# A change to a kernel

A Trainium2 kernel in raw Bass. Each change is traced through the code before it is run; then its result is given, and at the end why.

## The inputs

From the reference program:

~~~python
D_MODEL = 1024
BATCH = 1
SEQ = 512
DEPTH = 2
N_MIXERS = 2
EPS = 1e-6
ATTN_HEADS = 16
ATTN_KV_HEADS = 4
ATTN_HEAD_DIM = D_MODEL // ATTN_HEADS
ATTN_GROUP = ATTN_HEADS // ATTN_KV_HEADS
WINDOW = 128
BLOCK = 128
ROPE_THETA = 500000.0
ROPE_DIM = ATTN_HEAD_DIM // 4
Q_W = ATTN_HEADS * ATTN_HEAD_DIM
KV_W = ATTN_KV_HEADS * ATTN_HEAD_DIM
MEM_LEN = 256
MEM_HEADS = 4
MEM_HEAD_DIM = 128
MEM_W = MEM_HEADS * MEM_HEAD_DIM
LRU_WIDTH = D_MODEL
LRU_BLOCKS = 8
LRU_BLOCK_DIM = LRU_WIDTH // LRU_BLOCKS
LRU_C = 8.0
CONV_WIDTH = 4
CONV_LEFT = (CONV_WIDTH - 1) // 2
ATTN_IN_W = Q_W + 2 * KV_W + MEM_W
LRU_IN_W = 2 * LRU_WIDTH + MEM_W
MIX_OUT_W = Q_W + MEM_W
D_FF = 4 * D_MODEL
NEG = -1e30
GRID_W = 64
WIN_H_MAX = 8
WIN_W = 16
COL_BLOCK = 16
COL_SLAB = 32
NA_HEADS = 8
NA_HEAD_DIM = 64
NA_WIDTH = NA_HEADS * NA_HEAD_DIM
GLA_HEADS = 4
GLA_DK = 64
GLA_DV = 128
GLA_QK_WIDTH = GLA_HEADS * GLA_DK
GLA_V_WIDTH = GLA_HEADS * GLA_DV
GLA_GATE_RANK = 16
GLA_TAU = 16.0
def setup_inputs(seed=0):
    out = dict(first_inputs(seed))
    for name, value in second_inputs(seed + 1).items():
        if name != "x":
            out[name + "_2"] = value
    return out
def setup_inputs(seed=0):
    import zlib
    import numpy as np
    out = dict(_drawn_inputs(seed))
    spreads = {}
    factors = {'mem_norm': 7.019,
     'attn_sinks': 8.0,
     'lru_ba': 36.867,
     'lru_bx': 8.0,
     'ffn1_norm_2': 4.528,
     'na_rpb_2': 3.245,
     'na_gain_2': 16.299,
     'gla_gain_2': 27.004,
     'ffn2_norm_2': 6.389,
     'b_gate_f_2': 2.939,
     'b_gate_b_2': 2.746}
    for name, (base, spread) in spreads.items():
        noise = np.random.default_rng([zlib.crc32(name.encode()), seed]).standard_normal(out[name].shape)
        drawn = base * np.exp(spread * noise) if base else spread * noise
        out[name] = __import__('jax').numpy.asarray(drawn.astype(out[name].dtype))
    for name, factor in factors.items():
        out[name] = (out[name] * factor).astype(out[name].dtype)
    return out
~~~

## The kernel

This version passes the check below. Parts that the changes do not touch are left out, as marked.

~~~python
import itertools
import math
import numpy as np
import concourse.bass as bass
from concourse import mybir
F32 = mybir.dt.float32
F32R = mybir.dt.float32r
I32 = mybir.dt.int32
U8 = mybir.dt.uint8
ALU = mybir.AluOpType
ACT = mybir.ActivationFunctionType
AX_X = mybir.AxisListType.X
P = 128
D = 1024
DT = D // P
S = 512
SB = S // P
MEM = 256
DEPTH = 2
# ... lines 20 to 22 left out
WIN_HEADS, WIN_KV, WIN_GROUP, WIN_D = 16, 4, 4, 64
MEM_HEADS, MEM_D = 4, 128
CONV = 4
ROWS, COLS = 8, 64
CB = 16
SLAB_C = 32
NCB = COLS // CB
NA_HEADS, NA_D = 8, 64
GLA_HEADS, GLA_DK, GLA_DV = 4, 64, 128
GLA_TAU = 16.0
NEG = -1e30
SLAB_T = 16
BANK = 512
VEC = {}
_n = 0
for _name, _w in (("mem_norm", DT), ("norm", 12 * DT), ("conv_w", DT * CONV), ("conv_b", DT), ("ba", 2 * DT),
                  ("bx", 2 * DT), ("lam", 2 * DT), ("b_gate", DEPTH * 4), ("gla_gain", DEPTH), ("na_gain", DEPTH * 4),
                  ("sinks", WIN_HEADS), ("inv_freq", 1)):
    VEC[_name] = _n
    _n += _w
NVEC = _n
NA_OFF = [int(np.clip(j * CB - 8, 0, COLS - SLAB_C)) - j * CB for j in range(NCB)]
BW = SLAB_C + 16
RPB_W = 64
NEAR_ORDER = (0, 2, 1, 3)
LEVELS = [64, 32, 16, 8, 4, 2, 1]
class Phase:
    def __init__(self, name, kind, slabs, tiles, blocks, layer=None, group=None, norm=None, next_norm=None, src=None,
                 alpha=None, last=False, tile0=0):
        self.name, self.kind, self.slabs, self.tiles, self.blocks = name, kind, slabs, tiles, blocks
        self.ktiles = tiles // blocks
        self.layer, self.group, self.src, self.alpha, self.tile0 = layer, group, src, alpha, tile0
        self.norm = norm
        self.next_norm = next_norm
        self.last = last
def plan():
    ph = []
    norm = 0
    for l in range(DEPTH):
        if l == 0:
            ph.append(Phase("in1_0", "proj", 8, 16, 2, norm=norm, layer=0))
            for m in range(DEPTH):
                ph.append(Phase(f"memk{m}", "memory", 2, 16, 2, layer=m))
                ph.append(Phase(f"memv{m}", "memory", 2, 16, 1, layer=m))
            ph.append(Phase("out1_0", "resid", 8, 12, 1, src="mix", alpha=1.0, last=True, next_norm=norm + 1, layer=0))
        else:
            ph.append(Phase("in1_1", "mixer", 10, 16, 2, norm=norm, layer=1))
            ph.append(Phase("out1_1", "mixer", 6, 16, 4, alpha=1.0, last=True, next_norm=norm + 1, layer=1))
        norm += 1
        for h in range(2):
            ph.append(Phase(f"up1_{l}_{h}", "relu2", 8, 16, 2, norm=norm, group=h))
            ph.append(Phase(f"down1_{l}_{h}", "resid", 8, 16, 1, src="hid", alpha=1.0, last=h == 1,
                            next_norm=norm + 1 + (l == DEPTH - 1)))
        norm += 1
    norm += 1
    for l in range(DEPTH):
        for f in range(2):
            for h, n in enumerate((12, 10)):
                ph.append(Phase(f"up2_{l}_{f}_{h}", "swiglu", n, 16, 2, norm=norm, group=h))
                ph.append(Phase(f"down2_{l}_{f}_{h}", "resid", 8, n, 1, src="hid", alpha=0.5, last=h == 1,
                                next_norm=norm + 1))
            norm += 1
            if f == 0:
                ph.append(Phase(f"in2_{l}", "gated", 12, 16, 2, norm=norm, layer=2 + l))
                ph.append(Phase(f"out2_{l}", "resid", 4, 16, 4, src="mix", alpha=1.0, last=True, next_norm=norm + 1,
                                layer=2 + l))
                norm += 1
    at = dict(slab=0, hid=0, swi=0)
    for p in ph:
        p.at = dict(at)
        at["slab"] += p.slabs
        if p.kind == "relu2":
            at["hid"] += p.slabs * p.blocks
        if p.kind == "swiglu":
            at["hid"] += p.slabs
            at["swi"] += p.slabs
    return ph, at
PHASES, TOTAL = plan()
for _p, _next in zip(PHASES, PHASES[1:] + [None]):
# ... lines 102 to 107 stand in the diff
MEM_SLAB = BY_NAME["memk0"].at["slab"]
MEM_SLABS = 8
IN_TILES = (10, 8, 0, 2, 4, 6, 12, 14)
GATED_TILES = (12, 13, 14, 15, 8, 9, 10, 11, 16, 17, 18, 19, 0, 1, 4, 5, 20, 21, 22, 23, 2, 3, 6, 7)
NEAR_BLOCKS = ((16, 17), (18, 19)) + ((),) * 6
NEAR_OUT = ((), (), (0,), (1,), (2,), (3,), (4,), (5,))
ROPE_TILES = (8, 9, 0, 1, 2, 3, 4, 5, 6, 7)
MEM_UNITS = (0, 3, 7, 8, 11, 12, 15, 16)
MEM_SPLITS = {0: 2, 3: 3, 8: 4, 11: 6, 12: 7, 16: 8, 17: 9}
MEM_AHEAD = {11: 5}
OUT_FILL = {17: (0, 0, 4), 18: (0, 4, 8), 19: (1, 0, 4)}
STEPS = [256, 128] + LEVELS
NSTEP = len(STEPS)
PRODUCTS = [(None, None), (0, 0), (0, 1)] + [(s, None) for s in range(1, NSTEP)]
NPROD = len(PRODUCTS)
LAST_OF = [max(j for j, (t, _) in enumerate(PRODUCTS) if t == s) for s in range(NSTEP)]
SUB = 64
CODES = 32
GLINK = 2
SPREAD = (4, 5, 2, 3)
def level_bank(j, half):
    return 2 * ((2 * j + half + 2 * (j == NPROD - 1)) % 3)
def level_products(H, d):
    if H <= 64:
        return [(b * P, b * P, b * P, P) for b in range(SB)]
    if H == 128:
        return [((2 * d + m) * P, (2 * m + d) * P, (2 * m + 1 - d) * P, P) for d in range(2) for m in range(2)]
    return [(m * 256, (m + 2 * d) * P, (2 - 2 * d) * P, 256) for m in range(2)]
def program(nc, a, out):
    def sem(name):
        return nc.alloc_semaphore(name)
    base = 16512
    KB = 1024
    def at(name, shape, dt, off):
        return nc.alloc_sbuf_tensor_at(name, [P] + shape, dt, offset=base + off)
    o_x, o_xg, o_raw, o_spl, o_mem, o_big, o_const = (0, 16 * KB, 48 * KB, 64 * KB, 96 * KB, 112 * KB, 192 * KB)
    x = at("x", [DT, S], F32, o_x)
    xg_hi = at("xg_hi", [DT, S], F32R, o_xg)
    xg_lo = at("xg_lo", [DT, S], F32R, o_xg + 16 * KB)
    w_raw = at("w_raw", [2, SLAB_T * P], F32, o_raw)
    w_hi = at("w_hi", [2, SLAB_T * P], F32R, o_spl)
    w_lo = at("w_lo", [2, SLAB_T * P], F32R, o_spl + 16 * KB)
    eps_ones = at("eps_ones", [P], F32, o_mem)
    mk = [at(f"mk{l}", [MEM_HEADS, MEM], F32, o_mem + 8 * l * KB) for l in range(DEPTH)]
    mv = [at(f"mv{l}", [MEM // P, MEM_HEADS * MEM_D], F32, o_mem + (8 * l + 4) * KB) for l in range(DEPTH)]
    wg_lru = at("wg_lru", [4, 4 * P], F32, o_mem)
    hid_hi = at("hid_hi", [16, S], F32R, o_big)
    hid_lo = at("hid_lo", [16, S], F32R, o_big + 32 * KB)
    mem_raw = at("mem_raw", [DT, MEM], F32, o_big + 56 * KB)
    mem_hi = at("mem_hi", [DT, MEM], F32R, o_big + 48 * KB)
    mem_lo = at("mem_lo", [DT, MEM], F32R, o_big + 72 * KB)
    mem_sq = at("mem_sq", [DT, MEM], F32, o_big + 64 * KB)
    x_sq = at("x_sq", [DT, S], F32, o_big + 64 * KB)
    proj = at("proj", [24, S], F32, o_big)
    mixA_hi = at("mixA_hi", [12, S], F32R, o_big + 32 * KB)
    mixA_lo = at("mixA_lo", [12, S], F32R, o_big + 56 * KB)
    mixL_hi = at("mixL_hi", [DT, S], F32R, o_big)
    mixL_lo = at("mixL_lo", [DT, S], F32R, o_big + 16 * KB)
    mixM_hi = at("mixM_hi", [4, S], F32R, o_big + 32 * KB)
    mixM_lo = at("mixM_lo", [4, S], F32R, o_big + 40 * KB)
    mixN_hi = at("mixN_hi", [4, S], F32R, o_big + 72 * KB)
    mixN_lo = at("mixN_lo", [NCB, 8, P], F32R, o_big + 16 * KB)
    mixG_hi = at("mixG_hi", [4, S], F32R, o_big)
    mixG_lo = at("mixG_lo", [4, S], F32R, o_big + 40 * KB)
    rope_cos = at("rope_cos", [S], F32, o_big + 32 * KB)
    rope_sin = at("rope_sin", [S], F32, o_big + 34 * KB)
    rope_pos = at("rope_pos", [S], I32, o_big + 36 * KB)
    rope_ang = at("rope_ang", [S], F32, o_big + 38 * KB)
    rope_k = at("rope_k", [S], F32, o_big + 40 * KB)
    rope_r = at("rope_r", [2, S], F32, o_big + 42 * KB)
    vtok_w = at("vtok_w", [SB, WIN_KV * WIN_D], F32, o_big + 20 * KB)
    sc = at("sc", [2, 4, 384], F32, o_xg)
    pt = at("pt", [2, 3, BANK], F32, o_xg + 12 * KB)
    sc_first = [at("sc_first0", [4, 256], F32, o_big + 62 * KB), at("sc_first1", [4, 384], F32, o_big + 66 * KB)]
    sc_m = at("sc_m", [2, 2, 256], F32, o_xg)
    pt_m = at("pt_m", [2, 2, 2, P], F32, o_xg + 4 * KB)
    att = at("att", [GLA_HEADS, SB * SB, P], F32, o_big)
    dec = at("dec", [3, 2, 2, S], F32, o_big + 32 * KB)
    gqk = at("gqk", [4, S], F32, o_big + 56 * KB)
    nv = at("nv", [4, S], F32, o_big + 64 * KB)
    nq = at("nq", [4, S], F32, o_big + 72 * KB)
    vtok_g = at("vtok_g", [SB, GLA_HEADS * GLA_DV], F32, o_big + 32 * KB)
    gy = at("gy", [2, 2, S], F32, o_big + 40 * KB)
    gl = at("gl", [2, 2, S], F32, o_big + 48 * KB)
    gfin = at("gfin", [GLA_HEADS, S], F32, o_big + 40 * KB)
    gsq = at("gsq", [GLA_HEADS, S], F32, o_big + 48 * KB)
    vgat = at("vgat", [NCB, 4, 256], F32, o_big)
    o_all = at("o_all", [NCB, BANK], F32, o_big + 8 * KB)
    vtok_n = at("vtok_n", [NCB, 2, BANK], F32, o_big + 16 * KB)
    pt_n = at("pt_n", [2, 2, BANK], F32, o_big + 32 * KB)
    sc_n = at("sc_n", [2, 4, 256], F32, o_big + 48 * KB)
    nk = at("nk", [4, S], F32, o_big + 56 * KB)
    nsq = at("nsq", [S], F32, o_big + 64 * KB)
    rpb = at("rpb", [NA_HEADS, ROWS, BW], F32, o_mem)
    gla_mask = at("gla_mask", [len(LEVELS), P], U8, o_mem + 12 * KB)
    mask_raw = at("mask_raw", [len(LEVELS), P], I32, o_mem)
    ginv = at("ginv", [S], F32, o_mem + 14 * KB)
    code = at("code", [P], F32, o_mem + 14 * KB)
    codew = at("codew", [DT, CODES], F32, o_big + 64 * KB)
    wgate = at("wgate", [2, 256], F32, o_big + 66 * KB)
    gsum = at("gsum", [2, 2, S], F32, -8 * KB)
    xc = at("xc", [3, S], F32, o_big + 64 * KB)
    l_t = at("l_t", [2, 2, S], F32, o_big + 48 * KB)
    l_v = at("l_v", [2, 2, S], F32, o_big + 56 * KB)
    l_e = at("l_e", [2, 2, S], F32, o_big + 70 * KB)
    c = [o_const]
    def const(name, shape, dt=F32):
        size = int(np.prod(shape)) * mybir.dt.size(dt)
        t = at(name, shape, dt, c[0])
# ... lines 217 to 229 stand in the diff
    win_mask = const("win_mask", [3 * P])
    na_mask = const("na_mask", [3, SLAB_C])
    mx = const("mx", [4])
    nmx = const("nmx", [2, 4])
    smx = const("smx", [2, 4])
    esink = const("esink", [2, 4])
    rowsum = const("rowsum", [2, 4])
    den = const("den", [4])
    rec = const("rec", [4])
    nss = const("nss", [1])
    nvar = const("nvar", [1])
    npow = const("npow", [1])
    neg_half = const("neg_half", [1])
    eps_c = const("eps_c", [1])
    eps2_c = const("eps2_c", [1])
    nsink = const("nsink", [WIN_HEADS])
    lam_s = const("lam_s", [6, 2 * DT])
    hb = const("hb", [4 * DT])
    warm = const("warm", [1])
    assert base + c[0] <= 229344, c[0]
    gmid = esink[:].rearrange("p u (d f) -> p u d f", d=2)
    def v(name, i=0, n=1):
        return vec[:, VEC[name] + i:VEC[name] + i + n]
    mem_rms = sq[:, 0:MEM]
    mid_sq, mid_ss = tmp[:, 0, :], tmp[:, 1, :]
    ps = nc.alloc_psum_tensor("ps", [P, 8, BANK], F32)
    vec_in = sem("vec_in")
    const_in = sem("const_in")
    x_in = [sem("x_in0"), sem("x_in1")]
    mem_in = sem("mem_in")
    out_hi = sem("out_hi")
    win_in = sem("win_in")
    slab_in = [sem("slab_in0"), sem("slab_in1")]
    setup = sem("setup")
    hi_done = sem("hi_done")
    lo_done = sem("lo_done")
    mm_done = sem("mm_done")
    evac = sem("evac")
    mv_mm = sem("mv_mm")
    mem_sq_done = sem("mem_sq_done")
    mem_ss = sem("mem_ss")
    mem_rt = sem("mem_rt")
    mem_r = sem("mem_r")
    mem_g = sem("mem_g")
    mem_h = sem("mem_h")
    mem_ready = sem("mem_ready")
    first_hi = sem("first_hi")
    first_lo = sem("first_lo")
    xg_h = sem("xg_h")
# ... lines 279 to 284 stand in the diff
    end_rt = sem("end_rt")
    end_r = sem("end_r")
    end_bc = sem("end_bc")
    ss_mm = sem("ss_mm")
    ss_rt = sem("ss_rt")
    r_ready = sem("r_ready")
    silu_done = sem("silu_done")
    hval = sem("hval")
    hid_h = sem("hid_h")
    hid_ready = sem("hid_ready")
    s_ready = sem("s_ready")
    s_read = sem("s_read")
    mx_done = sem("mx_done")
    nm_ready = sem("nm_ready")
    sm_ready = sem("sm_ready")
    exp_done = sem("exp_done")
    esink_done = sem("esink_done")
    pt_psum = sem("pt_psum")
    pt_ready = sem("pt_ready")
    o_psum = sem("o_psum")
    den_done = sem("den_done")
    rec_read = sem("rec_read")
    rec_done = sem("rec_done")
    o_ready = sem("o_ready")
    ot_psum = sem("ot_psum")
    ot_hi = sem("ot_hi")
    ot_ready = sem("ot_ready")
    rope_step = sem("rope_step")
    rope_sc = sem("rope_sc")
    rope_in = sem("rope_in")
    rope_t = sem("rope_t")
    rope_u = sem("rope_u")
    rope_done = sem("rope_done")
    vt_psum = sem("vt_psum")
    vt_ready = sem("vt_ready")
    rpb_in = sem("rpb_in")
    b2_in = sem("b2_in")
    mask_ready = sem("mask_ready")
    vg_ready = sem("vg_ready")
    bias_ready = sem("bias_ready")
    nss_done = sem("nss_done")
    nvar_done = sem("nvar_done")
    npow_done = sem("npow_done")
    on_ready = sem("on_ready")
    cw_in = sem("cw_in")
    cw_ready = sem("cw_ready")
    code_mm = sem("code_mm")
    code_ready = sem("code_ready")
    z_mm = sem("z_mm")
    gy_done = sem("gy_done")
    gl_done = sem("gl_done")
    ga_done = sem("ga_done")
    gs_done = sem("gs_done")
    gprep = sem("gprep")
    diff_done = sem("diff_done")
    dec_done = sem("dec_done")
    fac_ready = sem("fac_ready")
    a_psum = sem("a_psum")
    a_read = sem("a_read")
    go_psum = sem("go_psum")
    gsq_done = sem("gsq_done")
    gss_psum = sem("gss_psum")
    grt_done = sem("grt_done")
    gr_done = sem("gr_done")
    gmid_done = sem("gmid_done")
    gr_mm = sem("gr_mm")
    gy_raw = sem("gy_raw")
    gsilu = sem("gsilu")
    gy_hi = sem("gy_hi")
    gyn_done = sem("gyn_done")
    g_out = sem("g_out")
    lam_s1 = sem("lam_s1")
    lam_e = sem("lam_e")
    wg_in = [sem(f"wg_in{n}") for n in range(5)]
    cv0 = sem("cv0")
    g_mm = sem("g_mm")
    gate_read = sem("gate_read")
    te_done = sem("te_done")
    v_done = sem("v_done")
# ... lines 364 to 522 left out
    MIX_IN, MIX_O = (BY_NAME[n].at["slab"] for n in ("in1_1", "out1_1"))
    MIX_END = MIX_O + 6
    MIX_NORM = BY_NAME["in1_1"].norm
    MIX_TILES = (0, 2, 8, 4, 10, 6, 12, 14, 16, 18)
    MIX_NEXT = BY_NAME["out1_1"].next_norm
    M1 = SECTIONS["mem1"]
    def mixed_in(tile):
        j = MIX_TILES.index(tile // 2 * 2)
        return EV0 + Q * (MIX_IN + j) + Q // 2 * (tile % 2 + 1)
    def half_out(h, b):
        return EV0 + Q * (MIX_O + 3 * h) + 3 * (b + 1)
    block = nc.Block()
    blk = block.__enter__()
    @blk.sync
    def _(sp):
        sp.dma_start(vec[:], a["vecs"]).then_inc(vec_in, 16)
        for s in range(2):
            sp.dma_start(x[:, 4 * s:4 * s + 4, :], a["x"][:, 4 * s:4 * s + 4, :]).then_inc(x_in[s], 16)
            sp.dma_start(w_raw[:, s, :], a["in1_0"][s]).then_inc(slab_in[s], 16)
        sp.dma_start(mem_raw[:], a["mem"]).then_inc(mem_in, 16)
        sp.dma_start(rope_pos[:], a["pos"]).then_inc(win_in, 16)
        sp.dma_start(win_mask[:], a["win_mask"]).then_inc(win_in, 16)
        sp.dma_start(ident[:], a["ident"]).then_inc(const_in, 16)
        sp.dma_start(na_mask[:], a["na_mask"]).then_inc(const_in, 16)
        for p in PHASES:
            w = p.tiles * P
            if p.name == "in1_1":
                sp.wait_ge(o_psum, SECTIONS["window"][-1].n + 1)
                sp.dma_start(wg_lru[:], a["gates"][:, 0:4].rearrange("p n w -> p n w")).then_inc(wg_in[0], 16)
                for j in range(p.slabs):
                    s = MIX_IN + j
                    sp.wait_ge(lo_done, s - 1)
                    sp.dma_start(w_raw[:, s % 2, :], a["in1_1"][j]).then_inc(slab_in[s % 2], 16)
                    if 5 <= j < 9:
                        sp.wait_ge(g_mm, j - 4)
                        sp.dma_start(wg_lru[:, j - 5, :], a["gates"][:, j - 1]).then_inc(wg_in[j - 4], 16)
                continue
            with sp.Fori(1 if p.name == "in1_0" else 0, p.slabs // 2) as i:
                for q in range(2):
                    sp.wait_ge(lo_done, 2 * i + (p.at["slab"] + q - 1))
                    sp.dma_start(w_raw[:, q, 0:w], a[p.name][bass.ds(2 * i + q, 1)].rearrange("s p w -> (s p) w"))\
                        .then_inc(slab_in[q], 16)
        for m in range(DT):
            sp.wait_ge(out_done, m + 1)
            sp.dma_start(out[m], x[:, m, :]).then_inc(out_st, 16)
        sp.wait_ge(out_st, 16 * DT)
    @blk.gpsimd
    def _(pool):
        pool.memset(neg_half[:], -0.5).then_inc(half_set, 1)
        pool.wait_ge(evac, EV0 + Q)
        pool.wait_ge(mem_in, 16)
        pool.tensor_tensor(mem_sq[:], mem_raw[:], mem_raw[:], ALU.mult).then_inc(mem_add, 1)
        for step, half in enumerate((4, 2, 1)):
            pool.wait_ge(mem_add, step + 1)
            pool.tensor_tensor(mem_sq[:, 0:half, :], mem_sq[:, 0:half, :], mem_sq[:, half:2 * half, :], ALU.add)\
                .then_inc(mem_sq_done if half == 1 else mem_add, 1)
        def rope_halves(n):
            if n == 0:
                pool.wait_ge(rope_sc, 1)
            else:
                pool.wait_ge(rope_t, 2 * n)
            pool.wait_ge(evac, EV0 + Q * (n + 2))
            t0 = ROPE_TILES[2 * n]
            for lane in (0, WIN_D):
                for to, src in ((lane, lane + 8), (lane + 8, lane)):
                    pool.dma_start(rope_r[to:to + 8, :, :], proj[src:src + 8, t0:t0 + 2, :]).then_inc(rope_in, 16)
        for n in range(len(ROPE_TILES) // 2):
            rope_halves(n)
        def tile(m):
            return x[:, bass.ds(m, 1), :].rearrange("p a s -> p (a s)")
        def sq_base(n):
            return (DT - 1) * (n - 1) - 4 * (n > gained(MIX_NEXT))
        def squares(n, wait, own=DT):
            pool.wait_ge(ss_mm, n)
            wait(0)
            pool.tensor_tensor(ssq[:], x[:, 0, :], x[:, 0, :], ALU.mult).then_inc(ssq_ready, 1)
            with pool.Fori(1, own) as m:
                wait(m)
                pool.wait_ge(ssq_ready, m + DT * n)
# ... lines 602 to 607 stand in the diff
            step = 1
            for m in range(DT):
                wait(m)
                if m == 0:
                    pool.memset(eps_ones[:], EPS).then_inc(mid_step, 1)
                t = mid_sq if m else ssq[:]
                if m:
                    pool.wait_ge(ssq_ready, m + DT * n)
                pool.tensor_scalar(t, x[:, m, :], v("norm", DT * MID + m), 1.0, ALU.mult, ALU.mult).then_inc(mid_step, 1)
                step += 1
                pool.wait_ge(mid_step, step)
                if m:
                    pool.tensor_tensor(t, t, t, ALU.mult).then_inc(mid_step, 1)
                    step += 1
                    pool.wait_ge(mid_step, step)
                    pool.tensor_tensor(ssq[:], ssq[:], t, ALU.add).then_inc(ssq_ready, 1)
                else:
                    pool.tensor_tensor(t, t, t, ALU.mult).then_inc(ssq_ready, 1)
                if m:
                    pool.wait_ge(mid_ss_ready, m)
                    pool.tensor_tensor(sq[:], x[:, m, :], x[:, m, :], ALU.mult).then_inc(sq_done, 1)
                    pool.wait_ge(sq_done, m + sq_base(n))
                    pool.tensor_tensor(mid_ss, mid_ss, sq[:], ALU.add).then_inc(mid_ss_ready, 1)
                else:
                    pool.tensor_tensor(mid_ss, x[:, m, :], x[:, m, :], ALU.mult).then_inc(mid_ss_ready, 1)
        def load_tables(p, l):
            wait_all_dense(pool, p.at["slab"])
            if l == 0:
                pool.wait_ge(ss_mm, gained(MID + 1) + 1)
                pool.dma_start(mask_raw[:], a["gla_mask"]).then_inc(b2_in, 16)
                pool.wait_ge(b2_in, 16)
                pool.tensor_copy(gla_mask[:], mask_raw[:]).then_inc(mask_ready, 1)
                pool.wait_ge(mask_ready, 1)
            for r in range(ROWS):
                pool.dma_start(rpb[r * CB:(r + 1) * CB, :, :, :], a["rpb"][l, :, :, 7 - r:15 - r, :])\
                    .then_inc(rpb_in, 16)
            pool.dma_start(wgate[:], a["wgate"][l]).then_inc(b2_in, 16)
            pool.dma_start(codew[:], a["codew"][l]).then_inc(cw_in, 16)
        def inv_root(n):
            pool.wait_ge(half_set, 1)
            pool.wait_ge(nvar_done, n + 1)
            pool.tensor_tensor(npow[:], nvar[:], neg_half[:], ALU.pow).then_inc(npow_done, 1)
        def exponents(l):
            pool.wait_ge(gs_done, l + 1)
            for s, H in enumerate(STEPS):
                if s == 0:
                    continue
                if s >= 3:
                    pool.wait_ge(a_psum, 2 * NPROD * l + 2 * (LAST_OF[s - 3] + 1))
                for part in range(2):
                    to = dec[:, s % 3, part].rearrange("p f s -> p (f s)").rearrange("p (n u h) -> p n u h", u=2, h=H)
                    for u in range(2):
                        d = 1 - (part + u) % 2
                        sums = gsum[:, d].rearrange("p f s -> p (f s)")
                        half = sums.rearrange("p (n u h) -> p n u h", u=2, h=H)[:, :, u, :]
                        m = H - 1 + d
                        mid = sums.rearrange("p (n h) -> p n h", h=2 * H)[:, :, m:m + 1].to_broadcast([P, S // H, H])
                        last = pool.tensor_tensor(to[:, :, u, :], (half, mid)[1 - u], (mid, half)[1 - u],
                                                  ALU.subtract)
                last.then_inc(diff_done, 1)
        def near(l):
            us = SECTIONS[f"near{l}"]
            pool.wait_ge(rpb_in, 16 * ROWS * (l + 1))
            pool.wait_ge(const_in, 32)
            def bias(u):
                off = NA_OFF[u.j] + 16
                var = {0: 0, -16: 2}.get(NA_OFF[u.j], 1)
                if u.m < 2:
                    pool.wait_ge(vt_psum, NVT[f"gla{l}"] + 2)
                else:
                    pool.wait_ge(s_read, us[u.m - 2].n + 1)
                pool.tensor_tensor(bias_n[:, u.m % 2].rearrange("p h (r c) -> p (h r) c", c=SLAB_C),
                                   rpb[:, 4 * u.half:4 * u.half + 4, :, off:off + SLAB_C]
                                   .rearrange("p h r c -> p (h r) c"),
                                   na_mask[:, var, :].unsqueeze(1).to_broadcast([P, 4 * ROWS, SLAB_C]),
                                   ALU.add).then_inc(bias_ready, 1)
            bias(us[0])
            bias(us[1])
            pool.wait_ge(evac, EV0 + Q * (GATED_AT[l] + 4))
            pool.wait_ge(go_psum, 2 * (l + 1))
            for j in range(NCB):
                c0 = j * CB + NA_OFF[j]
                for t in range(4):
                    last = pool.tensor_copy(vgat[:, j, t, :].rearrange("p (r c) -> p r c", c=SLAB_C),
                                            nv[:, t, :].rearrange("p (r c) -> p r c", c=COLS)
                                            [:, :, c0:c0 + SLAB_C])
                last.then_inc(vg_ready, 1)
            for u in us[2:]:
                bias(u)
            for j in range(NCB):
                inv_root(NCB * l + j)
        for p in PHASES:
            if p.name == "out1_1":
                n = gained(MIX_NEXT)
                squares(n, lambda m: pool.wait_ge(evac, 3 * m + half_out(0, 0)), 4)
                for b in range(4):
# ... lines 704 to 709 stand in the diff
            if p.name in ("up2_0_0_0", "up2_1_0_0"):
                load_tables(p, int(p.name[4]))
            if p.kind == "resid" and p.last:
                e = Q // p.blocks
                n, wait = gained(p.next_norm), lambda m: pool.wait_ge(evac, e * m + (EV0 + Q * p.at["slab"] + e))
                if p.name in ("out2_0", "out2_1"):
                    wait = lambda m: pool.wait_ge(evac, m + (EV0 + Q * (p.at["slab"] + 2) + 1))
# ... lines 717 to 723 stand in the diff
        def token_rms(n):
            pe.wait_ge(ssq_ready, DT * (n + 1))
            if n:
                pe.wait_ge(ss_rt, n)
            if n == 0:
                pe.matmul(ps[:, 7, :], ones[:], x_sq[:, 0, :], start=True, stop=True).then_inc(ss_mm, 1)
            elif n == gained(MID + 1):
                pe.wait_ge(mid_ss_ready, DT)
                pe.matmul(ps[:, 6, :], ones[:], mid_ss, start=True, stop=True).then_inc(mid_mm, 1)
# ... lines 733 to 739 stand in the diff
        def last_rms():
            pe.wait_ge(ssq_ready, DT * (gained(NORMS - 1) + 1) - 1)
            for part, src in enumerate((ssq[:], tmp[:, 0, :])):
                if part:
                    pe.wait_ge(end_sq, 1)
                for b in range(SB):
                    last = pe.matmul(ps[:, 4 + b, 0:1], src[:, b * P:(b + 1) * P], ones[:, 0:1],
                                     start=part == 0, stop=part == 1)
            last.then_inc(ss_mm, 1)
            pe.wait_ge(end_r, 1)
            for b in range(SB):
                last = pe.matmul(ps[:, 0, b * P:(b + 1) * P], rec[:, b:b + 1].to_broadcast([P, P]), ident[:],
                                 start=True, stop=True)
            last.then_inc(end_bc, 1)
        def product(p, src, ready=None, base_ready=0, rms=None):
            s0 = p.at["slab"]
            def slab(i, q, between=None):
                pe.wait_ge(lo_done, 2 * i + (s0 + q + 1))
                if not (isinstance(i, int) and s0 + 2 * i + q < 2):
                    pe.wait_ge(evac, 2 * Q * i + (EV0 + Q * (s0 + q - 1)))
                order = [(b, k) for b in range(p.blocks) for k in range(p.ktiles)]
                for b, k in order:
                    if ready is not None:
                        pe.wait_ge(ready, base_ready + k + 1)
                    parts = src(k)
                    t = (b * p.ktiles + k) * P
                    to = ps[:, 2 * q + b, :]
                    for m, (wp, xp) in enumerate(TERMS):
                        last = pe.matmul(to, (w_hi, w_lo)[wp][:, q, t:t + P], parts[xp],
                                         start=(k == 0 and m == 0), stop=(k == p.ktiles - 1 and m == 2))
                    if k == p.ktiles - 1:
                        last.then_inc(mm_done, Q // p.blocks)
                        if between is not None and b == 0:
                            between()
            first = 0
            if p.name == "out1_0":
                for q in range(2):
                    first_out(q, 8, 12)
                first = 1
            if rms is not None:
                if p.norm == MID + 1 or p.name in ("up2_0_1_0", "up2_1_1_0"):
                    slab(0, 0)
                    token_rms(rms)
                else:
                    slab(0, 0, lambda: token_rms(rms))
                slab(0, 1)
                first = 1
            if first < p.slabs // 2:
                with pe.Fori(first, p.slabs // 2) as i:
                    slab(i, 0)
                    slab(i, 1)
        def first_out(q, k0, k1):
            s = MEM_SLAB + MEM_SLABS + q
            if k0 == 0:
                pe.wait_ge(lo_done, s + 1)
                if q == 0:
                    pe.wait_ge(evac, EV0 + Q * s)
                    pe.wait_ge(ot_ready, SECTIONS["window"][15].f + 1)
            for k in range(k0, k1):
                for m, (wp, xp) in enumerate(TERMS):
                    last = pe.matmul(ps[:, 6 + q, :], (w_hi, w_lo)[wp][:, q, k * P:(k + 1) * P],
                                     (mixA_hi, mixA_lo)[xp][:, k, :], start=(k == 0 and m == 0),
                                     stop=(k == 11 and m == 2))
            if k1 == 12:
                last.then_inc(mm_done, Q)
        def gated_out(l, m):
            s, q, b = OUT2_AT[l] + m // 4, m // 4, m % 4
            if m == 0:
                pe.wait_ge(gy_ready, l + 1)
            if b == 0:
                pe.wait_ge(lo_done, s + 1)
            if m < 2:
                pe.wait_ge(evac, EV0 + Q * OUT2_AT[l])
            else:
                pe.wait_ge(evac, EV0 + Q * OUT2_AT[l] + m - 1)
            for k in range(4):
                t = (b * 4 + k) * P
                for n, (wp, xp) in enumerate(TERMS):
                    last = pe.matmul(ps[:, 6 + m % 2, :], (w_hi, w_lo)[wp][:, q, t:t + P], (mixG_hi, mixG_lo)[xp][:, k, :],
                                     start=(k == 0 and n == 0), stop=(k == 3 and n == 2))
# ... lines 820 to 963 left out
        def gated(p):
# ... lines 965 to 1028 left out
            def sums():
                pe.wait_ge(gsq_done, 2 * l + 2)
                for hd in range(GLA_HEADS):
                    last = pe.matmul(ps[32 * hd:32 * hd + 32, 4, :], ones[:, 0:32], gsq[:, hd, :],
                                     start=True, stop=True)
                last.then_inc(gss_psum, 1)
            def spread():
                pe.wait_ge(gr_done, l + 1)
                pe.wait_ge(gy_raw, 2 * l + 2)
                for hd in range(GLA_HEADS):
                    row = slice(32 * hd, 32 * hd + 1)
                    last = pe.matmul(ps[:, SPREAD[hd], :], ones[row, :], ginv[row, :], start=True, stop=True)
# ... lines 1041 to 1055 left out
            half_slab(s0, 0, 0, DT * gained(p.norm))
            token_rms(gained(p.norm))
# ... lines 1058 to 1062 left out
            gate_products(l, gained(p.norm))
# ... lines 1064 to 1160 left out
        def mixer():
            def dense(j, between=None):
# ... lines 1163 to 1165 left out
                for b in range(2):
                    for k in range(DT):
                        if j == 0:
                            pe.wait_ge(xg_ready, DT * gained(MIX_NORM) + k + 1)
# ... lines 1170 to 1177 left out
            def gates(n):
                pe.wait_ge(wg_in[max(0, n - 3)], 16)
                pe.wait_ge(conv_done, n + 1)
                if n == 0:
                    pe.wait_ge(ss_rt, gained(MIX_NORM) + 1)
# ... lines 1183 to 1207 left out
            dense(0, lambda: token_rms(gained(MIX_NORM)))
# ... lines 1209 to 1257 left out
        for p in PHASES:
# ... lines 1259 to 1276 left out
            else:
                product(p, lambda k: (xg_hi[:, k, :], xg_lo[:, k, :]), xg_ready, DT * gained(p.norm),
                        rms=gained(p.norm) if p.group == 0 else None)
        last_rms()
    @blk.scalar
    def _(act):
# ... lines 1283 to 1317 left out
        def epilogue(p):
# ... lines 1319 to 1330 left out
            def resid(i, q):
                if not p.last or p.next_norm == NORMS - 1:
                    return
                for b in range(p.blocks):
# ... lines 1335 to 1337 left out
                    g = vec[:, bass.ds(m + (VEC["norm"] + DT * p.next_norm), 1)]
# ... lines 1339 to 1344 left out
        def rms(n):
            act.wait_ge(ss_mm, gained(n) + 1)
            act.activation(r_bc[:], ps[:, 7, :], ACT.Sqrt, bias=(eps2_c if n == MID + 1 else eps_c)[:],
                           scale=1.0 / D).then_inc(ss_rt, 1)
            if n == MID + 1:
# ... lines 1350 to 1416 left out
        def mixer():
# ... lines 1418 to 1468 left out
            def next_high(h, b):
                m = 4 * h + b
                act.wait_ge(evac, half_out(h, b))
                if h:
                    if b >= 2:
                        act.wait_ge(ssq_ready, DT * gained(MIX_NEXT) + 3 + b)
# ... lines 1475 to 1620 left out
        def near_out(p):
            l = p.layer - 2
            for m in range(DT):
                act.wait_ge(evac, EV0 + Q * (p.at["slab"] + 2) + m + 1)
                act.activation(xg_hi[:, m, :], x[:, m, :], ACT.Copy, scale=v("norm", DT * p.next_norm + m)).then_inc(xg_h, 1)
# ... lines 1626 to 1642 left out
        for n, p in enumerate(PHASES):
            if p.kind == "memory":
                continue
            if p.next_norm == MID + 1:
# ... lines 1647 to 1668 left out
        act.wait_ge(ss_mm, gained(NORMS - 1) + 1)
        act.activation(den[:].unsqueeze(2), ps[:, 4:8, 0:1], ACT.Sqrt, bias=eps_c[:], scale=1.0 / D).then_inc(end_rt, 1)
    @blk.vector
    def _(dve):
        def pick(t, j):
            return t[:, bass.ds(j, 1), :].rearrange("p a s -> p (a s)")
        def split_low(s, q, w, i=0, stride=0):
            dve.wait_ge(hi_done, (s + 1) + stride * i)
            dve.tensor_tensor(w_lo[:, q, 0:w], w_raw[:, q, 0:w], w_hi[:, q, 0:w].bitcast(F32), ALU.subtract)\
# ... lines 1678 to 1698 left out
        def epilogue(p):
# ... lines 1700 to 1721 left out
            def relu2(i, q):
# ... lines 1723 to 1730 left out
                for b in range(2):
                    j = 4 * i + (2 * q + b)
                    dve.wait_ge(hid_h, j + (p.at["hid"] + 1))
                    dve.tensor_tensor(pick(hid_lo, j), tmp[:, b, :], pick(hid_hi, j).bitcast(F32), ALU.subtract)\
                        .then_inc(hid_ready, 1)
            def swiglu(i, q):
# ... lines 1737 to 1745 left out
                dve.tensor_tensor(pick(hid_lo, j), tmp[:, 1, :], pick(hid_hi, j).bitcast(F32), ALU.subtract)\
                    .then_inc(hid_ready, 1)
            def resid(i, q):
# ... lines 1749 to 1756 left out
                if p.name == "out1_0" and isinstance(i, int) and i == q == 0:
                    dve.wait_ge(out_hi, 1)
                    dve.tensor_tensor(w_lo[:, 0, 0:6 * P], w_raw[:, 0, 0:6 * P], w_hi[:, 0, 0:6 * P].bitcast(F32),
                                      ALU.subtract)
                    dve.wait_ge(hi_done, s0 + 3)
                    dve.tensor_tensor(w_lo[:, 0, 6 * P:12 * P], w_raw[:, 0, 6 * P:12 * P],
                                      w_hi[:, 0, 6 * P:12 * P].bitcast(F32), ALU.subtract).then_inc(lo_done, 1)
                if not p.last or p.next_norm == NORMS - 1:
                    return
                for b in range(p.blocks):
                    m = 2 * p.blocks * i + (p.blocks * q + b)
                    dve.wait_ge(xg_h, m + (DT * gained(p.next_norm) + 1))
                    g = vec[:, bass.ds(m + (VEC["norm"] + DT * p.next_norm), 1)]
                    dve.scalar_tensor_tensor(out=pick(xg_lo, m), in0=pick(x, m), scalar=g,
                                             in1=pick(xg_hi, m).bitcast(F32), op0=ALU.mult, op1=ALU.subtract)\
# ... lines 1772 to 1774 left out
        def rms(n):
            dve.wait_ge(ss_rt, gained(n) + 1)
            dve.reciprocal(r_bc[:], r_bc[:]).then_inc(r_ready, 1)
            dve.wait_ge(r_ready, gained(n) + 1)
        def middle_norm(slab):
# ... lines 1780 to 1783 left out
            if 2 <= slab < 2 + DT:
                m = slab - 2
                dve.scalar_tensor_tensor(out=x[:, m, :], in0=x[:, m, :], scalar=v("norm", DT * MID + m),
# ... lines 1787 to 1794 left out
        def memory_low():
            for k in range(DT):
                dve.wait_ge(mem_h, k + 1)
                dve.tensor_tensor(mem_lo[:, k, :], mem_raw[:, k, :], mem_hi[:, k, :].bitcast(F32), ALU.subtract)\
# ... lines 1799 to 1819 left out
        def front(u, n):
# ... lines 1821 to 1843 left out
            if u.kind == "window":
# ... lines 1845 to 1848 left out
                dve.tensor_tensor(smx[:, u.n % 2, :], nmx[:, u.n % 2, :], sinks, ALU.subtract)\
# ... lines 1850 to 1858 left out
        def finish_window(u):
# ... lines 1860 to 1867 left out
            dve.tensor_tensor(u.lo, o, u.hi.bitcast(F32), ALU.subtract).then_inc(ot_ready, 1)
# ... lines 1869 to 1883 left out
        def finish(u, between=None):
            dve.wait_ge(ot_psum, u.f + 1)
            src = ps[:, u.ot_bank, u.ot_col:u.ot_col + u.ntile * P]
            if u.kind == "near":
# ... lines 1888 to 1895 left out
                for s_, hi, lo, g in parts:
                    last = dve.scalar_tensor_tensor(out=lo, in0=s_, scalar=g, in1=hi.bitcast(F32), op0=ALU.mult,
                                                    op1=ALU.subtract)
                last.then_inc(ot_ready, 1)
            else:
# ... lines 1901 to 1903 left out
                dve.tensor_tensor(u.lo[0], s_, u.hi[0].bitcast(F32), ALU.subtract).then_inc(ot_ready, 1)
# ... lines 1905 to 1992 left out
        def mixer():
# ... lines 1994 to 2059 left out
            def low(n):
                dve.wait_ge(y_hi, n + 1)
                dve.tensor_tensor(mixL_lo[:, n, :], l_y[:, n % 2, :], mixL_hi[:, n, :].bitcast(F32), ALU.subtract)\
# ... lines 2063 to 2067 left out
            def next_low(h, b):
                m = 4 * h + b
                dve.wait_ge(xg_h, DT * gained(MIX_NEXT) + m + 1)
                dve.scalar_tensor_tensor(out=xg_lo[:, m, :], in0=x[:, m, :], scalar=v("norm", DT * MIX_NEXT + m),
                                         in1=xg_hi[:, m, :].bitcast(F32), op0=ALU.mult, op1=ALU.subtract)\
# ... lines 2073 to 2139 left out
        def gate_sums(l):
# ... lines 2141 to 2146 left out
            for f in range(2):
                dve.tensor_tensor_scan(gsum[:, 0, f, :], gy[:, 0, f, :], gl[:, 0, f, :], 0.0, ALU.add, ALU.subtract)
            dve.wait_ge(gl_done, 2 * l + 2)
            for f in range(2):
                last = dve.tensor_tensor_scan(gsum[:, 1, f, 1:S], gy[:, 1, f, 0:S - 1], gl[:, 1, f, 0:S - 1], 0.0,
                                              ALU.add, ALU.subtract)
            last.then_inc(gs_done, 1)
            dve.wait_ge(gs_done, l + 1)
        def gated(p):
# ... lines 2156 to 2171 left out
            def split_half(n, part):
                dve.wait_ge(hi_done, s0 + n + 1)
                w = slice(SLAB_T * P // 2 * part, SLAB_T * P // 2 * (part + 1))
                low = dve.tensor_tensor(w_lo[:, n % 2, w], w_raw[:, n % 2, w], w_hi[:, n % 2, w].bitcast(F32),
                                        ALU.subtract)
# ... lines 2177 to 2225 left out
            def gate_low():
                dve.wait_ge(gy_hi, l + 1)
                dve.tensor_tensor(mixG_lo[:], gfin[:], mixG_hi[:].bitcast(F32), ALU.subtract).then_inc(gy_ready, 1)
# ... lines 2229 to 2309 left out
        def near_out(p):
            s0 = p.at["slab"] + 2
            def next_low(m):
                dve.wait_ge(xg_h, DT * gained(p.next_norm) + m + 1)
                dve.scalar_tensor_tensor(out=xg_lo[:, m, :], in0=x[:, m, :], scalar=v("norm", DT * p.next_norm + m),
                                         in1=xg_hi[:, m, :].bitcast(F32), op0=ALU.mult, op1=ALU.subtract)\
# ... lines 2316 to 2325 left out
        dve.memset(ones[:], 1.0).then_inc(setup, 1)
# ... lines 2327 to 2330 left out
        both = v("norm", DT * (MID + 1), DT)
        dve.tensor_tensor(both, both, v("norm", DT * MID, DT), ALU.mult).then_inc(gain_ready, 1)
# ... lines 2333 to 2339 left out
        for q in range(2):
            for m in range(4 * q, 4 * q + 4):
                dve.wait_ge(xg_h, m + 1)
                dve.scalar_tensor_tensor(out=xg_lo[:, m, :], in0=x[:, m, :], scalar=v("norm", m),
                                         in1=xg_hi[:, m, :].bitcast(F32), op0=ALU.mult, op1=ALU.subtract)\
                    .then_inc(xg_ready, 1)
            if q == 0:
                for n, (ready, done) in enumerate(((first_hi, first_lo), (hi_done, lo_done))):
                    h = slice(DT * P * n, DT * P * (n + 1))
                    dve.wait_ge(ready, 1)
                    dve.tensor_tensor(w_lo[:, 0, h], w_raw[:, 0, h], w_hi[:, 0, h].bitcast(F32), ALU.subtract)\
# ... lines 2351 to 2354 left out
        for half, add, done in ((4, 1, 1), (2, 1, 2), (1, DT - 2, 0)):
            dve.tensor_tensor(x_sq[:, 0:half, :], x_sq[:, 0:half, :], x_sq[:, half:2 * half, :], ALU.add)\
                .then_inc(ssq_ready, add)
            if done:
                dve.wait_ge(ssq_ready, done)
        for p in PHASES:
            if p.kind == "memory":
                continue
            if p.next_norm == MID + 1:
# ... lines 2364 to 2398 left out
        for m in range(DT):
            dve.scalar_tensor_tensor(out=x[:, m, :], in0=x[:, m, :], scalar=v("norm", DT * (NORMS - 1) + m),
# ... lines 2401 to 2517 left out
~~~

## The check

Each version is built for the chip and then run in the instruction-level simulator with its race detector on. The run must end, and the outputs must be finite and agree with the reference within bounds. A version can fail by a data race, a semaphore race, a deadlock, NaN or inf, wrong values, a read of memory that it has not written, or a refusal by the build. The simulator fills memory that was never written with NaN and refuses most reads of bytes that still belong to an earlier tile.

## Change 1, to the kernel above

~~~diff
--- before.py
+++ after.py
@@ -102,6 +102,8 @@
     _p.next_tiles = _next.tiles if _next else 0
 NORMS = 12
 MID = 4
+def split_before(n):
+    return n - 1 - (n > gained(MID + 1))
 def gained(n):
     return n - (n > MID)
 BY_NAME = {_p.name: _p for _p in PHASES}
@@ -217,13 +219,16 @@
         c[0] += (size + 31) // 32 * 32
         return t
     ident = const("ident", [P])
+    ones_r = at("ones_r", [P], F32R, c[0])
     ones = const("ones", [P])
     vec = const("vec", [NVEC])
     r_bc = const("r_bc", [S])
     l_y = at("l_y", [2, S], F32, c[0])
     gv = at("gv", [4, S], F32, c[0])
     bias_n = at("bias_n", [2, 4, ROWS * SLAB_C], F32, c[0])
+    ssq_lo = at("ssq_lo", [S], F32R, c[0])
     ssq = const("ssq", [S])
+    ssq_hi = at("ssq_hi", [S], F32R, c[0])
     sq = const("sq", [S])
     l_w = at("l_w", [2, S], F32, c[0])
     tmp = const("tmp", [2, S])
@@ -279,6 +284,8 @@
     xg_ready = sem("xg_ready")
     sq_done = sem("sq_done")
     ssq_ready = sem("ssq_ready")
+    ssq_h = sem("ssq_h")
+    ssq_split = sem("ssq_split")
     xsq_done = sem("xsq_done")
     mem_add = sem("mem_add")
     end_sq = sem("end_sq")
@@ -602,6 +609,11 @@
                 pool.tensor_tensor(sq[:], tile(m), tile(m), ALU.mult).then_inc(sq_done, 1)
                 pool.wait_ge(sq_done, m + sq_base(n))
                 pool.tensor_tensor(ssq[:], ssq[:], sq[:], ALU.add).then_inc(ssq_ready, 1)
+        def split_sums(n):
+            pool.wait_ge(ssq_ready, DT * (n + 1))
+            pool.tensor_copy(ssq_hi[:], ssq[:]).then_inc(ssq_h, 1)
+            pool.wait_ge(ssq_h, split_before(n) + 1)
+            pool.tensor_tensor(ssq_lo[:], ssq[:], ssq_hi[:].bitcast(F32), ALU.subtract).then_inc(ssq_split, 1)
         def two_squares(n, wait):
             pool.wait_ge(vec_in, 16)
             pool.wait_ge(ss_mm, n)
@@ -704,6 +716,7 @@
                     pool.wait_ge(half_sq, b + 1)
                     pool.wait_ge(ssq_ready, 4 + b + DT * n)
                     pool.tensor_tensor(ssq[:], ssq[:], tmp[:, b % 2, :], ALU.add).then_inc(ssq_ready, 1)
+                split_sums(n)
             if p.kind == "gated":
                 exponents(p.layer - 2)
                 near(p.layer - 2)
@@ -717,7 +730,10 @@
                 if p.next_norm == MID + 1:
                     two_squares(n, wait)
                 else:
-                    squares(n, wait, DT - 1 if p.next_norm == NORMS - 1 else DT)
+                    last = p.next_norm == NORMS - 1
+                    squares(n, wait, DT - 1 if last else DT)
+                    if not last:
+                        split_sums(n)
     TERMS = ((0, 0), (0, 1), (1, 0))
     @blk.tensor
     def _(pe):
@@ -733,7 +749,9 @@
                 pe.matmul(ps[:, 7, :], ones[:], ssq[:], start=True, stop=False)
                 pe.matmul(ps[:, 7, :], eps_ones[:], mid_ss, start=False, stop=True).then_inc(ss_mm, 1)
             else:
-                pe.matmul(ps[:, 7, :], ones[:], ssq[:], start=True, stop=True).then_inc(ss_mm, 1)
+                pe.wait_ge(ssq_split, split_before(n) + 1)
+                pe.matmul(ps[:, 7, :], ones_r[:], ssq_hi[:], start=True, stop=False)
+                pe.matmul(ps[:, 7, :], ones_r[:], ssq_lo[:], start=False, stop=True).then_inc(ss_mm, 1)
         def memory_sums():
             pe.wait_ge(mem_sq_done, 1)
             pe.matmul(ps[:, 6, 0:MEM], ones[:], mem_sq[:, 0, :], start=True, stop=True).then_inc(mem_ss, 1)
~~~

### Trace

**Step 1. The diff, hunk by hunk.**
- Module level: `split_before(n)`, an index function calling `gained`.
- Constants: `ones_r` (F32R) at the offset of `ones`; `ssq_lo` (F32R) at the offset of `ssq`; `ssq_hi` (F32R) at the offset of `sq`.
- Semaphores: `ssq_h`, `ssq_split`.
- Pool: `split_sums(n)` reads `ssq`, writes `ssq_hi`, then writes `ssq_lo`.
- Pool, `out1_1`: a call of `split_sums(n)` after the four additions.
- Pool, last residual phases: a call after `squares`, except for the final norm and `two_squares`.
- PE, `token_rms`, else branch: one F32 matmul becomes two F32R matmuls into bank 7, behind a wait on `ssq_split`.

**Step 2. Is `gained` defined when `split_before` needs it?** `split_before` stands above `def gained`, but its body runs only when engine code is traced, long after both exist. No name error.

**Step 3. Addresses.** `ident` takes 512 bytes, so `ones_r` and `ones` both start at `o_const` + 512, 512 bytes each. `ssq_lo` is taken at `c[0]` just before `ssq = const(...)`, so both cover the same 2048 bytes. `ssq_hi` is taken just before `sq = const(...)`, so it covers `sq`. `at` does not move `c[0]`, so the assertion on 229344 sees no growth, and all starts are multiples of 4. The same bytes also belong to `l_y` (ssq, sq), and to `gv` and `bias_n` (8192 bytes each: ssq, sq, both rows of tmp). `mem_rms` is `sq[:, 0:MEM]`.

**Step 4. Do the split counts agree on both sides?** From `plan()`, the `next_norm` values are 1, 2, 3, 5, 6, 7, 8, 9, 10, 11. Through `gained` they become n = 1, 2, 3, 4, 5, 6, 7, 8, 9, 10. `two_squares` handles n = 4 (`next_norm == MID + 1`), and n = 10 is `NORMS - 1`; neither splits. Splits therefore occur in the order 1, 2, 3, 5, 6, 7, 8, 9. `split_before` gives 0, 1, 2 for the first three. For n = 5 it is 5 - 1 - 1 = 3, and for n = 9 it is 7. These equal the number of earlier splits each time, so `ssq_h` and `ssq_split` climb 1 to 8. PE takes the else branch for exactly n = 1, 2, 3, 5 to 9; n = 0 and n = 4 have their own branches, and n = 10 goes through `last_rms`. Each wait has its own increment.

**Step 5. Does any split start too early?** The first line is `pool.wait_ge(ssq_ready, DT * (n + 1))`. Through n = 0 the vector engine adds 1 + 1 + 6 = 8. For n = 1, `squares` adds 1 and then 7 in its loop, reaching 16 = 8 * 2. For `out1_1`, n = 3, `squares(n, ..., 4)` gives 4 increments, and the four additions for b = 0..3 give 4 more: 24 + 8 = 32 = 8 * 4. The call is indented at the level of the `for`, hence runs once. The wait needs the completion of the last addition, which is also the last reader of `sq` within `squares`. So the write of `ssq_hi` over `sq` has no earlier pool reader open.

**Step 6. The two pool instructions between themselves.** The Trainium skill's GPSIMD reference says consecutive Pool instructions are no barrier between cores. Here `pool.wait_ge(ssq_h, split_before(n) + 1)` stands between copy and subtraction. The subtraction reads `ssq` and writes `ssq_lo` on exactly the same addresses, element for element, same width. An exact in-place operation that goes element for element has no element read after it is overwritten. All operands are in SBUF, so GpSimd may touch them.

**Step 7. Could the next round overwrite `ssq_hi` while PE still reads it?** Before, only `ssq` had to survive until the matmul; now `sq` must as well. `squares(n)` opens with `pool.wait_ge(ss_mm, n)`. `two_squares` has the same wait. `ss_mm` rises on the second matmul alone; matmuls complete in program order, so the first one's read of `ssq_hi` is over too. For n = 2, `ss_mm` >= 2 means rounds 0 and 1 are finished, and round 1 was the last split. For n = 4, `ss_mm` >= 4 covers round 3; for n = 10 it covers round 9. The pool side is covered.

**Step 8. Other engines on the `sq` bytes.** `mem_rms` is used before the first split at n = 1, whose `squares(1)` already writes `sq`. `l_y` serves the mixer and `gv` the gated phases; `l_y[:, 0]` and `gv[:, 0]` lie on `ssq`, which was already read by the rms matmul, while row 1 lies on `sq`. Would row 1 be written with only the old, weaker protection? Those writers are in left-out lines. What is visible is that the mixer's gates wait `ss_rt` at `gained(MIX_NORM) + 1` in `gates(0)`, and that `ss_rt` follows `ss_mm`. `bias_n` is written by pool after `vt_psum` of the gla section, far behind the rms of the phase. The writer lines of `l_y` and `gv` are unseen, so no fault can be set down there; values scaled by `r_bc` would come after `ss_mm`. The `tmp` rows used by `relu2` and `swiglu` are not touched by the split.

**Step 9. PE branch.** Bank 7 is written with `start=True, stop=False`, then `start=False, stop=True`, nothing between them, same columns, all four quadrants. The skill's PSUM page makes this overwrite, then add. The preceding `pe.wait_ge(ss_rt, n)` keeps the previous round's rms read of bank 7 by ScalarE apart. The new wait covers both operands, since `ssq_split` comes after `ssq_h`. Both operands of each matmul are F32R, as `w_hi` and `xg_hi` are.

**Step 10. Who writes `ones_r`?** `dve.memset(ones[:], 1.0)` fills those bytes under the name `ones`, as F32. No instruction writes under the name `ones_r`. By address the bytes are written, and the n = 0 rms matmul has already read them, so no NaN comes from there. The value 1.0 is exact in any reduced mantissa. Whether the builder demands that an F32R operand come from an F32R write is not shown, and the Trainium skill does not say; this stays the residual risk.

**Step 11. Values.** `ssq_hi` is the rounded sum, `ssq_lo` the remainder; ones times both restores the sum nearly to F32. Should the copy not round, the remainder would be zero and the matmul would see only reduced precision on positive sums, a small relative error halved by the root. `two_squares` and `last_rms` still read an unsplit `ssq`, which nothing has replaced, as no split runs at n = 4 or 10.

**Step 12. Can the new waits form a cycle?** `split_sums` waits only on pool increments: `ssq_ready`, already due, and its own `ssq_h`. PE waits on `ssq_split`, which pool reaches without anything later from PE. In `out1_1` the split comes before `exponents` and the later phases. No cycle.

**Step 13. Weighing.** Counts, aliasing and matmul flags all agree. The riskiest new access is PE's read of `ssq_hi` on the bytes of `sq`; `pool.wait_ge(ss_mm, n)` closes it against the next round. What remains open is an unseen writer of `l_y` or `gv` and a possible builder rule on `ones_r`. The forecast is a pass.

Verdict before the run: it passes the check (chance of passing: 80 in 100).

### Result

The version read memory that it had not written, or went out of bounds.

~~~text
RuntimeError: Attempt to read data for sbuf tensor ones_r_122 (id: 79) accessed memory that's potentially conflicting with
  - ones_123 (line 144, 
~~~

## Trying a fix

The message refuses a read of `ones_r_122` (id: 79), because its bytes belong to `ones_123`; "line 144" stands on the side of `ones_123`, where the text is cut. The change places `ones_r` with `at` at the offset that `ones` then takes, and only `dve.memset(ones[:], 1.0)` writes there. `ssq_hi` and `ssq_lo` also alias other tensors, but each is written under its own name before PE reads it; `ones_r` never is. Step 10 noticed the missing write but took the address to suffice. Writing `ones_r` in place would only turn later reads of `ones` into conflicts. A repair can supply separate bytes, one F32R write, and an order before PE's first read. `split_sums` already leads to PE's wait, so the copy goes there.

~~~diff
--- before.py
+++ after.py
@@ -220,5 +220,5 @@
         return t
     ident = const("ident", [P])
-    ones_r = at("ones_r", [P], F32R, c[0])
+    ones_r = const("ones_r", [P], F32R)
     ones = const("ones", [P])
     vec = const("vec", [NVEC])
@@ -611,7 +611,9 @@
                 pool.tensor_tensor(ssq[:], ssq[:], sq[:], ALU.add).then_inc(ssq_ready, 1)
         def split_sums(n):
+            if split_before(n) == 0:
+                pool.tensor_copy(ones_r[:], ones[:]).then_inc(ssq_h, 1)
             pool.wait_ge(ssq_ready, DT * (n + 1))
             pool.tensor_copy(ssq_hi[:], ssq[:]).then_inc(ssq_h, 1)
-            pool.wait_ge(ssq_h, split_before(n) + 1)
+            pool.wait_ge(ssq_h, split_before(n) + 2)
             pool.tensor_tensor(ssq_lo[:], ssq[:], ssq_hi[:].bitcast(F32), ALU.subtract).then_inc(ssq_split, 1)
         def two_squares(n, wait):
~~~

`ones_r` gets its own bytes and one write. The constants grow from 15136 to 15648 bytes, below the 16224 that the assertion leaves. The extra increment of `ssq_h` is counted by the raised wait, so `ssq_split` follows the copy. The copy follows `ss_mm` of round 0, whose matmul read `ones`; that this read follows the memset likely rests on a left-out wait. Unseen writers of `gv` and `l_y` remain the main risk, but a pass is more likely. Chance of passing: 80 in 100.

The patched version passed the check.

The pass confirms that `ones_r`, with its own 512 bytes and a copy under its own name, is read without refusal; the patched version was not run on a chip. The patch only quiets the check, since by address PE reads the same 1.0 in both versions, and it keeps the split into `ssq_hi` and `ssq_lo`. Separate bytes are not the only way: a single tensor can be read through `bitcast`, as `ssq_hi[:].bitcast(F32)` is. It costs 512 bytes and one Pool copy. That the memset precedes that copy was a guess at a left-out wait, which the race detector did not contradict.

## Why change 1 failed

The deciding rule is the check's: it "refuses most reads of bytes that still belong to an earlier tile". Ownership goes by the tensor that last wrote the bytes, not by address. Before the change, `token_rms` read `ones` under the name that the memset had written, so nothing stood against the read.

By the code's addresses a chip would read 1.0 in the failing version too, whose bit pattern a reduced mantissa keeps. Only the checker objects.

The trace in hindsight. Step 10 met the exact place and went wrong there. It wrote "No instruction writes under the name `ones_r`", then closed with "By address the bytes are written". The check's own sentence about bytes of an earlier tile should have turned that finding into the failure. It looked instead to a builder rule about F32R operands, and step 13 carried that as the only doubt on `ones_r`.

The patched version keeps `ssq_hi` and `ssq_lo` over the bytes of other tensors and passed, so shared bytes alone are not refused.

Step 13 ranked `ssq_hi` as the riskiest access; that was `ones_r`. Its sentence that the aliasing agrees is false for the same reason. The counts of step 4 hold on a recount: eight splits, at n = 1, 2, 3, 5 to 9, with values 0 to 7. Two slips decide nothing: in step 4 `NORMS - 1` is 11, which `gained` turns into n = 10, and in step 5 the last addition of `out1_1` reads `tmp`, not `sq`, whose readers the same wait covers. Step 8's open doubt about `l_y` and `gv` concerns lines that the patched version shares, and it passed the simulator.

To carry over. When a change adds a second tensor name over bytes filled under another name, find, before each read, a write under the name that is read, with no write under another name to those bytes in between; without one this simulator refuses most such reads. With one, it accepted `ssq_hi` and `ssq_lo` on shared bytes and `ones_r` on its own.
